# Expert phase epilogue: the last block's output copy shared by ScalarE and VectorE, and its store moved to the sync queue in two halves

A Trainium2 kernel in raw Bass, reviewed for correctness before it was run.

## The reference

~~~python
import math
import jax
import jax.numpy as jnp
from jax import lax
import numpy as np
D_MODEL = 1024
BATCH = 1
SEQ = 1024
DEPTH = 2
N_MIXERS = 2
N_SWA_LAYERS = (DEPTH + 1) // 2
N_DIFF_LAYERS = DEPTH // 2
HEAD_DIM = 64
QBLK = 128
SWA_HEADS = D_MODEL // HEAD_DIM
SWA_KV_HEADS = SWA_HEADS // 4
SWA_GROUP = SWA_HEADS // SWA_KV_HEADS
WINDOW = 128
KBLK = QBLK + 2 * WINDOW
SWA_QKV_WIDTH = (SWA_HEADS + 2 * SWA_KV_HEADS) * HEAD_DIM
DIFF_HEADS = D_MODEL // (2 * HEAD_DIM)
DIFF_VDIM = 2 * HEAD_DIM
DIFF_QKV_WIDTH = 2 * DIFF_HEADS * HEAD_DIM * 2 + DIFF_HEADS * DIFF_VDIM
N_GROUPS = 4
EXPERTS_PER_GROUP = 8
N_EXPERTS = N_GROUPS * EXPERTS_PER_GROUP
TOP_K = 2
D_EXPERT = D_MODEL // 2
MOE_BLK = 128
NORM_EPS = 1e-6
SUBLN_EPS = 1e-5
kernel_name = "hybrid_swa_diffattn_hmoe_encoder"
def rmsnorm(x, g, eps=NORM_EPS):
    xf = x.astype(jnp.float32)
    y = xf * lax.rsqrt(jnp.mean(xf * xf, axis=-1, keepdims=True) + eps)
    return y.astype(x.dtype) * g
def alibi_slopes(n_heads):
    h = jnp.arange(1, n_heads + 1, dtype=jnp.float32)
    return jnp.exp2(-8.0 * h / n_heads)
def lambda_init_fn(layer_idx):
    return 0.8 - 0.6 * math.exp(-0.3 * layer_idx)
def windowed_gqa_attention(h, w_qkv, w_o, sink):
    b, s, _ = h.shape
    nb = s // QBLK
    qkv = h @ w_qkv
    q = qkv[..., :SWA_HEADS * HEAD_DIM]
    k = qkv[..., SWA_HEADS * HEAD_DIM:(SWA_HEADS + SWA_KV_HEADS) * HEAD_DIM]
    v = qkv[..., (SWA_HEADS + SWA_KV_HEADS) * HEAD_DIM:]
    q = q.reshape(b, s, SWA_KV_HEADS, SWA_GROUP, HEAD_DIM) * (HEAD_DIM ** -0.5)
    k = k.reshape(b, s, SWA_KV_HEADS, HEAD_DIM)
    v = v.reshape(b, s, SWA_KV_HEADS, HEAD_DIM)
    pad = ((0, 0), (WINDOW, WINDOW), (0, 0), (0, 0))
    kp = jnp.pad(k, pad)
    vp = jnp.pad(v, pad)
    qb = q.reshape(b, nb, QBLK, SWA_KV_HEADS, SWA_GROUP, HEAD_DIM).transpose(1, 0, 2, 3, 4, 5)
    slopes = alibi_slopes(SWA_HEADS).reshape(SWA_KV_HEADS, SWA_GROUP)[:, :, None, None]
    sink_l = sink.astype(jnp.float32).reshape(SWA_KV_HEADS, SWA_GROUP)[:, :, None, None]
    def block(args):
        qi, i = args
        start = i * QBLK
        kb = lax.dynamic_slice_in_dim(kp, start, KBLK, axis=1)
        vb = lax.dynamic_slice_in_dim(vp, start, KBLK, axis=1)
        qpos = start + jnp.arange(QBLK)
        kpos = start - WINDOW + jnp.arange(KBLK)
        dist = jnp.abs(qpos[:, None] - kpos[None, :])
        valid = (kpos[None, :] >= 0) & (kpos[None, :] < s) & (dist <= WINDOW)
        logits = jnp.einsum('bqkgd,bskd->bkgqs', qi, kb).astype(jnp.float32)
        logits = logits - slopes * dist.astype(jnp.float32)
        logits = jnp.where(valid, logits, -jnp.inf)
        m = jnp.maximum(jnp.max(logits, axis=-1, keepdims=True), sink_l)
        p = jnp.exp(logits - m)
        denom = jnp.sum(p, axis=-1, keepdims=True) + jnp.exp(sink_l - m)
        probs = (p / denom).astype(vb.dtype)
        return jnp.einsum('bkgqs,bskd->bqkgd', probs, vb)
    out = lax.map(block, (qb, jnp.arange(nb)))
    out = out.transpose(1, 0, 2, 3, 4, 5).reshape(b, s, SWA_HEADS * HEAD_DIM)
    return out @ w_o
def differential_attention(h, w_qkv, w_o, lam, subln_g, lambda_init):
    b, s, _ = h.shape
    nb = s // QBLK
    qk_w = 2 * DIFF_HEADS * HEAD_DIM
    qkv = h @ w_qkv
    q = qkv[..., :qk_w].reshape(b, s, DIFF_HEADS, 2, HEAD_DIM) * (HEAD_DIM ** -0.5)
    k = qkv[..., qk_w:2 * qk_w].reshape(b, s, DIFF_HEADS, 2, HEAD_DIM)
    v = qkv[..., 2 * qk_w:].reshape(b, s, DIFF_HEADS, DIFF_VDIM)
    lamf = lam.astype(jnp.float32)
    lam_full = (jnp.exp(jnp.sum(lamf[0] * lamf[1])) - jnp.exp(jnp.sum(lamf[2] * lamf[3]))
                + lambda_init)
    slopes = alibi_slopes(DIFF_HEADS)[None, :, None, None, None]
    kpos = jnp.arange(s)
    qb = q.reshape(b, nb, QBLK, DIFF_HEADS, 2, HEAD_DIM).transpose(1, 0, 2, 3, 4, 5)
    def block(args):
        qi, i = args
        qpos = i * QBLK + jnp.arange(QBLK)
        dist = jnp.abs(qpos[:, None] - kpos[None, :]).astype(jnp.float32)
        logits = jnp.einsum('bqhcd,bshcd->bhcqs', qi, k).astype(jnp.float32) - slopes * dist
        a = jax.nn.softmax(logits, axis=-1)
        wmap = a[:, :, 0] - lam_full * a[:, :, 1]
        return jnp.einsum('bhqs,bshe->bqhe', wmap.astype(v.dtype), v)
    o = lax.map(block, (qb, jnp.arange(nb)))
    o = o.transpose(1, 0, 2, 3, 4).reshape(b, s, DIFF_HEADS, DIFF_VDIM)
    o = rmsnorm(o, subln_g, eps=SUBLN_EPS) * (1.0 - lambda_init)
    return o.reshape(b, s, DIFF_HEADS * DIFF_VDIM) @ w_o
def hierarchical_moe(h, w_group, b_group, w_router, b_router, w_gate, w_up, w_down):
    b, s, d = h.shape
    x2 = h.reshape(b * s, d)
    n = x2.shape[0]
    lg = (x2 @ w_group + b_group).astype(jnp.float32)
    pg_all = jax.nn.softmax(lg, axis=-1)
    g = jnp.argmax(lg, axis=-1)
    pg = jnp.take_along_axis(pg_all, g[:, None], axis=1)[:, 0]
    le = (x2 @ w_router + b_router).astype(jnp.float32).reshape(n, N_GROUPS, EXPERTS_PER_GROUP)
    le = jnp.take_along_axis(le, g[:, None, None], axis=1)[:, 0]
    pe = jax.nn.softmax(le, axis=-1)
    top_p, top_i = lax.top_k(pe, TOP_K)
    top_p = top_p / jnp.sum(top_p, axis=-1, keepdims=True)
    weights = pg[:, None] * top_p
    eid = g[:, None] * EXPERTS_PER_GROUP + top_i
    flat_e = eid.reshape(-1)
    flat_w = weights.reshape(-1)
    flat_t = jnp.arange(n * TOP_K) // TOP_K
    order = jnp.argsort(flat_e)
    se, st, sw = flat_e[order], flat_t[order], flat_w[order]
    counts = jnp.zeros((N_EXPERTS,), jnp.int32).at[flat_e].add(1)
    padded = ((counts + MOE_BLK - 1) // MOE_BLK) * MOE_BLK
    start = jnp.cumsum(counts) - counts
    pend = jnp.cumsum(padded)
    pstart = pend - padded
    dest = pstart[se] + (jnp.arange(n * TOP_K) - start[se])
    cap = n * TOP_K + N_EXPERTS * MOE_BLK
    n_blocks = cap // MOE_BLK
    slot_tok = jnp.zeros((cap,), jnp.int32).at[dest].set(st)
    slot_w = jnp.zeros((cap,), x2.dtype).at[dest].set(sw.astype(x2.dtype))
    block_e = jnp.minimum(jnp.searchsorted(pend, jnp.arange(n_blocks) * MOE_BLK, side='right'),
                          N_EXPERTS - 1)
    xs = x2[slot_tok].reshape(n_blocks, MOE_BLK, d)
    def expert_block(args):
        xb, e = args
        hid = jax.nn.silu(xb @ w_gate[e]) * (xb @ w_up[e])
        return hid @ w_down[e]
    ys = lax.map(expert_block, (xs, block_e)).reshape(cap, d)
    out = jnp.zeros_like(x2).at[slot_tok].add(ys * slot_w[:, None])
    return out.reshape(b, s, d)
def setup_inputs(seed: int = 0) -> dict:
    key = jax.random.key(seed)
    ks = jax.random.split(key, 20)
    f32 = jnp.float32
    nrm = lambda k, shape, scale: jax.random.normal(k, shape, f32) * scale
    return {
        "x": jax.random.normal(ks[0], (BATCH, SEQ, D_MODEL), f32),
        "norm_mix": 1.0 + nrm(ks[1], (DEPTH, D_MODEL), 0.02),
        "norm_ffn": 1.0 + nrm(ks[2], (DEPTH, D_MODEL), 0.02),
        "swa_w_qkv": nrm(ks[3], (N_SWA_LAYERS, D_MODEL, SWA_QKV_WIDTH), D_MODEL ** -0.5),
        "swa_w_o": nrm(ks[4], (N_SWA_LAYERS, SWA_HEADS * HEAD_DIM, D_MODEL), (SWA_HEADS * HEAD_DIM) ** -0.5),
        "swa_sink": nrm(ks[5], (N_SWA_LAYERS, SWA_HEADS), 0.5),
        "diff_w_qkv": nrm(ks[6], (N_DIFF_LAYERS, D_MODEL, DIFF_QKV_WIDTH), D_MODEL ** -0.5),
        "diff_w_o": nrm(ks[7], (N_DIFF_LAYERS, DIFF_HEADS * DIFF_VDIM, D_MODEL), (DIFF_HEADS * DIFF_VDIM) ** -0.5),
        "diff_lambda": nrm(ks[8], (N_DIFF_LAYERS, 4, HEAD_DIM), 0.1),
        "diff_subln": 1.0 + nrm(ks[9], (N_DIFF_LAYERS, DIFF_VDIM), 0.02),
        "moe_w_group": nrm(ks[10], (DEPTH, D_MODEL, N_GROUPS), D_MODEL ** -0.5),
        "moe_b_group": nrm(ks[11], (DEPTH, N_GROUPS), 0.01),
        "moe_w_router": nrm(ks[12], (DEPTH, D_MODEL, N_EXPERTS), D_MODEL ** -0.5),
        "moe_b_router": nrm(ks[13], (DEPTH, N_EXPERTS), 0.01),
        "moe_w_gate": nrm(ks[14], (DEPTH, N_EXPERTS, D_MODEL, D_EXPERT), D_MODEL ** -0.5),
        "moe_w_up": nrm(ks[15], (DEPTH, N_EXPERTS, D_MODEL, D_EXPERT), D_MODEL ** -0.5),
        "moe_w_down": nrm(ks[16], (DEPTH, N_EXPERTS, D_EXPERT, D_MODEL), D_EXPERT ** -0.5),
        "final_norm": 1.0 + nrm(ks[17], (D_MODEL,), 0.02),
    }
def reference(x, norm_mix, norm_ffn, swa_w_qkv, swa_w_o, swa_sink, diff_w_qkv, diff_w_o,
              diff_lambda, diff_subln, moe_w_group, moe_b_group, moe_w_router, moe_b_router,
              moe_w_gate, moe_w_up, moe_w_down, final_norm):
    for i in range(DEPTH):
        hn = rmsnorm(x, norm_mix[i])
        j = i // N_MIXERS
        if i % N_MIXERS == 0:
            x = x + windowed_gqa_attention(hn, swa_w_qkv[j], swa_w_o[j], swa_sink[j])
        else:
            x = x + differential_attention(hn, diff_w_qkv[j], diff_w_o[j], diff_lambda[j],
                                           diff_subln[j], lambda_init_fn(i))
        x = x + hierarchical_moe(rmsnorm(x, norm_ffn[i]), moe_w_group[i], moe_b_group[i],
                                 moe_w_router[i], moe_b_router[i], moe_w_gate[i],
                                 moe_w_up[i], moe_w_down[i])
    return rmsnorm(x, final_norm)
_drawn_inputs = setup_inputs
def setup_inputs(seed=0):
    import zlib
    import numpy as np
    out = dict(_drawn_inputs(seed))
    spreads = {}
    factors = {}
    for name, (base, spread) in spreads.items():
        noise = np.random.default_rng([zlib.crc32(name.encode()), seed]).standard_normal(out[name].shape)
        drawn = base * np.exp(spread * noise) if base else spread * noise
        out[name] = jnp.asarray(drawn.astype(out[name].dtype))
    for name, factor in factors.items():
        out[name] = (out[name] * factor).astype(out[name].dtype)
    return out
~~~

## The kernel before

This version passed the check below.

Parts that the change does not touch are left out, as marked.

~~~python
import math
from contextlib import ExitStack
import concourse.bass as bass
from concourse import mybir
F32 = mybir.dt.float32
F32R = mybir.dt.float32r
I32 = mybir.dt.int32
ALU = mybir.AluOpType
ACT = mybir.ActivationFunctionType
AX = mybir.AxisListType.X
P = 128
T = 1024
D = 1024
NT = T // P
KD = D // P
HALF = 512
HEAD = 64
Q_SCALE = HEAD ** -0.5
NORM_EPS = 1e-6
SUBLN_EPS = 1e-5
MASKED = -1e30
HALVES = (slice(0, 64), slice(64, 128))
GROUPS = 4
PER_GROUP = 8
EXPERTS = GROUPS * PER_GROUP
HIDDEN = 512
KH = HIDDEN // P
TOP_K = 2
CAP = 96
SPARE = T * TOP_K // CAP
ROWS = EXPERTS + SPARE
COLS = ROWS + 2
EXTRA = 24
STEPS = T // CAP
PIECE = KD * HIDDEN // 2
EARLY = 4
# ... lines 37 to 49 left out
class Trunk:
    def __init__(self, nc, stack):
        self.nc, self.stack, self.used = nc, stack, []
    def sem(self, name):
        handle = self.nc.alloc_semaphore(name=name)
        self.used.append(handle)
        return handle
    def lasting_sem(self, name):
        return self.nc.alloc_semaphore(name=name)
    def clear_semaphores(self):
# ... lines 60 to 71 left out
        for h in self.used:
            self.nc.release_semaphore(h)
        self.used = []
def setup(t):
    nc = t.nc
    keep = t.stack.enter_context
    t.x = keep(nc.sbuf_tensor("x_res", [P, NT, D], F32))
    t.ident = keep(nc.sbuf_tensor("ident", [P, P], F32))
    t.zero_col = keep(nc.sbuf_tensor("zero_col", [P, 1], F32))
    t.eps_col = keep(nc.sbuf_tensor("eps_col", [P, 1], F32))
    t.weight = keep(nc.sbuf_tensor("choice_weight", [P, 2, NT], F32))
# ... lines 83 to 85 left out
    t.out_slot = keep(nc.sbuf_tensor("choice_slot", [P, 2 * NT], I32))
    t.shared = keep(nc.sbuf_tensor("shared", [P, 3 * 4 * 3 * P], F32))
# ... lines 88 to 100 left out
class Router:
    def __init__(self, t, keep):
        sb = lambda what, *shape: keep(t.nc.sbuf_tensor(f"router_{what}", [P, *shape], F32))
# ... lines 104 to 114 left out
class Gain:
    def __init__(self, t, keep):
        self.b, self.loaded = keep(t.nc.sbuf_tensor("gain_b", [P, D], F32)), t.lasting_sem("gain_loaded")
# ... lines 118 to 135 left out
def gather_back(t, pool, m, into, landed):
    tt, c = divmod(m, 2)
    pool.indirect_dma_start(out=into, out_offset=None, in_=t.dram[1],
                            in_offset=bass.IndirectOffsetOnAxis(t.out_slot[:, c * NT + tt:c * NT + tt + 1], 0)).then_inc(landed, 16)
class Combined:
    def __init__(self, t, name, more=()):
# ... lines 142 to 278 left out
class Projections:
    COLS = 3 * P
# ... lines 281 to 287 left out
    def load(self, sp, step):
        raw = self.first_raw if isinstance(step, int) and step == 0 else self.raw
        at = 0
        for column, n in self.columns(step):
            sp.dma_start(raw[:, :, at:at + n], self.w_qkv[:, :, bass.ds(column, n)]).then_inc(self.loaded, 16)
            at += n
    def sync(self, sp, steps):
# ... lines 295 to 298 left out
    def high_part(self, act, step, j):
# ... lines 300 to 304 left out
        raw, cols = self.first_raw if first else self.raw, slice(j * P, (j + 1) * P)
        act.copy(self.hi[:, :, cols], raw[:, :, cols]).then_inc(self.hi_done, 1)
    def low_part(self, dve, step, j):
        first = isinstance(step, int) and step == 0
# ... lines 309 to 334 left out
class OutProjection:
# ... lines 336 to 356 left out
    def high_weights(self, act, k):
        if k == 0:
            act.wait_ge(self.projections.done, 6 * self.steps)
        self.wait_staged(act, k)
        act.copy(self.w_hi[:, k, :], self.staged(k)).then_inc(self.w_hi_done, 1)
    def low_weights(self, pool, k):
        pool.wait_ge(self.w_hi_done, k + 1)
        pool.tensor_tensor(self.w_lo[:, k, :], self.staged(k), self.w_hi[:, k, :].bitcast(F32), ALU.subtract)\
            .then_inc(self.w_lo_done, 1)
    def tensor(self, pe, tt, ks=range(KD)):
        pe.wait_ge(self.o_lo_done, 2 * tt + 2)
        for k in ks:
# ... lines 369 to 371 left out
            for n in range(2):
                if k == 0 and tt >= 2:
                    pe.wait_ge(self.added, 2 * (tt - 2) + n + 1)
                cols = slice(n * HALF, (n + 1) * HALF)
                last = three_passes(pe, self.banks[:, 2 * (tt % 2) + n, :],
                                    (self.o_hi[:, tt % 2, rows], self.o_lo[:, tt % 2, rows]),
# ... lines 378 to 380 left out
    def vector(self, dve, tt):
        self.wait_staged(dve, KD + tt)
        dve.wait_ge(self.done, tt + 1)
        for n in range(2):
            cols = slice(n * HALF, (n + 1) * HALF)
            dve.tensor_tensor(self.t.x[:, tt, cols], self.banks[:, 2 * (tt % 2) + n, :], self.staged(KD + tt)[:, cols],
                              ALU.add).then_inc(self.added, 1)
def windowed_attention(t, gain, w_qkv, w_o, sink, x_rows, args):
    nc = t.nc
    KV = 4
    QH = 4
    NQ = KV * QH
    WIN = 3 * P
# ... lines 394 to 396 left out
    TILES = sum(tiles)
    with ExitStack() as ctx:
        sb = lambda *a: ctx.enter_context(nc.sbuf_tensor(*a))
        S = ctx.enter_context(nc.psum_tensor("a0_S", [P, 4, HALF], F32))
        TO = ctx.enter_context(nc.psum_tensor("a0_TO", [P, 4, HALF], F32))
        TB, O = TO[:, 0:2, :], TO[:, 2:4, :]
# ... lines 403 to 437 left out
        with nc.Block() as block:
# ... lines 439 to 463 left out
            def _(act):
                norm.table(act)
                norm.scalar(act, [lambda j=j: projections.high_part(act, 0, j) for j in range(3)])
                def group(g, last_group):
# ... lines 468 to 476 left out
                    def turned_out(i):
                        for j in range(tiles[i]):
                            c = TILES * g + before[i] + j
                            act.wait_ge(p_turned, c + 1)
                            act.copy(pT[:, i % 2, j, :], TB[:, (before[i] + j) % 2, :]).then_inc(pT_ready, 1)
                    for o in range(6):
                        if o == 5:
                            turned_out(0)
                        act.wait_ge(proj_done, 6 * g + o + 1)
                        (j, n), out = projections.order[o], projected(o)
                        cols = slice(n * HALF, (n + 1) * HALF)
                        if j < 2:
                            for e, part in enumerate(HALVES):
                                last = act.mul(q_parts[part, 2 * j + e, cols], out[part], Q_SCALE)
                            last.then_inc(hi_ready, 1)
                        else:
                            for there in HALVES:
                                act.copy(k_hi[there, cols], out[0:64])
                            act.copy(kvT[:, cols], out).then_inc(hi_ready, 1)
                        if n == 1 and j < 2 and not last_group:
                            projections.high_part(act, g + 1, j)
# ... lines 498 to 513 left out
                def output_parts(tt):
# ... lines 515 to 517 left out
                    for b in range(2):
                        act.copy(out_proj.o_hi[:, tt % 2, b * HALF:(b + 1) * HALF].rearrange("p (k n) -> p k n", k=4),
                                 oT[:, tt, 4 * b:4 * b + 4, :]).then_inc(out_proj.o_hi_done, 1)
                with act.Fori(0, KV - 1) as g:
# ... lines 522 to 528 left out
            def _(dve):
# ... lines 530 to 541 left out
                OWN = 4 + 5 * NT
                def o_part(tt):
                    for b in range(2):
                        dve.wait_ge(out_proj.o_hi_done, 2 * tt + b + 1)
                        part = slice(b * HALF, (b + 1) * HALF)
                        dve.tensor_tensor(out_proj.o_lo[:, tt % 2, part].rearrange("p (k n) -> p k n", k=4),
                                          oT[:, tt, 4 * b:4 * b + 4, :],
                                          out_proj.o_hi[:, tt % 2, part].bitcast(F32).rearrange("p (k n) -> p k n", k=4),
                                          ALU.subtract).then_inc(out_proj.o_lo_done, 1)
                def group(g, last_group):
                    own = Step(dve, dve_own, OWN * g)
                    own(dve.tensor_copy(sink4[:, :], sinks[:, bass.ds(g * QH, QH)]))
                    def value_rows(b):
                        dve.wait_ge(v_turned, 2 * g + b + 1)
                        source = TB[:, b, :].rearrange("p (a c) -> p a c", c=P)[:, :, HEAD:P]
                        for copy in range(2):
                            last = dve.tensor_copy(v_rows[:, 4 * b:4 * b + 4, copy, :], source)
                        last.then_inc(v_rows_ready, 1)
                    def masked_scores(i):
# ... lines 561 to 583 left out
                    def heads_out(i):
                        dve.wait_ge(pv_done, 8 * g + i + 1)
                        out = O[:, i % 2, :].rearrange("p (h n) -> p h n", h=QH)
                        for e, part in enumerate((slice(0, 64), slice(64, 128))):
                            last = dve.tensor_copy(oT[part, i, bass.ds(2 * g, 2), :], out[part, e:QH:2, :])
                        last.then_inc(oT_ready, 1)
                    for o in range(6):
# ... lines 591 to 594 left out
                        (j, n), out = projections.order[o], projected(o)
                        cols = slice(n * HALF, (n + 1) * HALF)
                        for e, part in enumerate(HALVES):
                            if j < 2:
# ... lines 599 to 640 left out
            def _(pe):
                AHEAD, REST = {6: range(0, 2), 7: range(2, 3)}, range(3, KD)
# ... lines 643 to 730 left out
def route(t, name, layer, moe):
    nc = t.nc
    NL = GROUPS + EXPERTS
    PAD = EXPERTS // 2
    PARTS = ((0, NT // 2), (NT // 2, NT))
    with ExitStack() as ctx:
        sb = lambda *a: ctx.enter_context(nc.sbuf_tensor(*a))
        ps = lambda *a: ctx.enter_context(nc.psum_tensor(*a))
        turn_banks = ps(f"{name}_T", [P, 4, HALF], F32)
        L_ps = ps(f"{name}_L", [P, 2, HALF], F32)
        turned = lambda tt: turn_banks[:, 2 * (tt % 2):2 * (tt % 2) + 2, :].rearrange("p b (k n) -> p (b k) n", k=4)
        R_ps = ps(f"{name}_R", [P, HALF], F32)
        C_ps = moe.spare_ps
        table_ps, owner_ps = L_ps[0:CAP, 0, 0:EXPERTS], L_ps[0:1, 1, 0:P]
# ... lines 745 to 793 left out
        with nc.Block(no_gpsimd_drain=True) as block:
# ... lines 795 to 820 left out
            def _(act):
                def logits_out(part):
                    a, b = PARTS[part]
                    act.wait_ge(logits_done, b)
                    act.copy(lT[:, a * P:b * P], L_ps[0:NL, part, :]).then_inc(lT_ready, 1)
                for tt in range(NT):
                    if tt:
# ... lines 828 to 833 left out
                    if tt >= 2:
                        act.wait_ge(logits_done, tt - 1)
                    act.copy(xT[:, tt % 2, :, :], turned(tt)).then_inc(xT_ready, 1)
                    act.wait_ge(squared, tt + 1)
                    act.activation(rms[:, tt:tt + 1], ssq[:, tt:tt + 1], ACT.Sqrt, bias=t.eps_col[:, :],
# ... lines 839 to 1032 left out
def differential_attention(t, w_qkv, w_o, lambda_init, x_rows, args):
    nc = t.nc
    HEADS = 8
    VD = 2 * HEAD
    QK = HEADS * 2 * HEAD
    SPAN = 2 * T - P
    with ExitStack() as ctx:
        sb = lambda *a: ctx.enter_context(nc.sbuf_tensor(*a))
        S = ctx.enter_context(nc.psum_tensor("a1_S", [P, 4, HALF], F32))
        TO = ctx.enter_context(nc.psum_tensor("a1_TO", [P, 4, HALF], F32))
        TB, O = TO[:, 0:2, :], TO[:, 2:4, :]
# ... lines 1044 to 1080 left out
        with nc.Block() as block:
# ... lines 1082 to 1101 left out
            def _(act):
# ... lines 1103 to 1109 left out
                def head(h, last_head):
# ... lines 1111 to 1118 left out
                    def output_square(i):
                        act.wait_ge(o_ready, NT * h + i + 1)
                        if i >= 1:
                            act.wait_ge(o_squared, NT * h + i)
                        act.activation(o_square, o_rows[:, i, bass.ds(h, 1), :].rearrange("p a b -> p (a b)"), ACT.Square,
                                       bias=t.zero_col[:, :], accum_out=o_ss[:, i, bass.ds(h, 1)]).then_inc(o_squared, 1)
                    for o in range(6):
                        act.wait_ge(proj_done, 6 * h + o + 1)
                        (j, n), out = projections.order[o], projected(o)
                        cols = slice(n * HALF, (n + 1) * HALF)
                        if j == 0:
                            for c, part in enumerate(HALVES):
                                last = act.mul(q_parts[part, c, cols], out[part], Q_SCALE)
                            last.then_inc(hi_ready, 1)
                        elif j == 1:
                            for c, part in enumerate(HALVES):
                                for there in HALVES:
                                    last = act.copy(k_hi[there, c, cols], out[part])
                            last.then_inc(hi_ready, 1)
                        else:
                            act.copy(vT[:, cols], out).then_inc(vT_ready, 1)
                            act.wait_ge(v_turned, 2 * h + n + 1)
                            act.copy(v_rows[:, 4 * n:4 * n + 4, :], TB[:, n, :].rearrange("p (a b) -> p a b", b=VD))\
                               .then_inc(v_rows_ready, 1)
                        if n == 1 and j < 2 and not last_head:
# ... lines 1144 to 1149 left out
                    for i in range(NT):
# ... lines 1151 to 1161 left out
                        for b in range(2):
                            act.wait_ge(m_turned, 2 * n + b + 1)
                            act.copy(mixT[:, i % 2, b * HALF:(b + 1) * HALF], TB[:, b, :]).then_inc(mixT_ready, 1)
                        if last_head and i == NT - 1:
                            output_parts(0)
# ... lines 1167 to 1177 left out
                def output_parts(tt):
                    for b in range(2):
                        act.wait_ge(o_turned, 2 * tt + b + 1)
                        if tt >= 2:
                            act.wait_ge(out_proj.done, tt - 1)
                        act.activation(out_proj.o_hi[:, tt % 2, b * HALF:(b + 1) * HALF], o_banks(tt)[:, b, :], ACT.Copy,
                                       scale=sub_g[:, :]).then_inc(out_proj.o_hi_done, 1)
                with act.Fori(0, HEADS - 1) as h:
# ... lines 1186 to 1190 left out
            def _(dve):
# ... lines 1192 to 1210 left out
                OWN = 2 * NT + 1
                def head(h, last_head):
# ... lines 1213 to 1238 left out
                    def head_out(i):
                        dve.wait_ge(pv_done, NT * h + i + 1)
                        dve.tensor_scalar(o_rows[:, i, bass.ds(h, 1), :].rearrange("p a b -> p (a b)"), O[:, i % 2, 0:VD],
                                          inv2[:, i % 4, 0:1], None, ALU.mult).then_inc(o_ready, 1)
                    for o in range(6):
                        (j, n), out = projections.order[o], projected(o)
                        if j < 2:
                            dve.wait_ge(hi_ready, 4 * h + o + 1)
                        cols = slice(n * HALF, (n + 1) * HALF)
                        for c, part in enumerate(HALVES):
                            if j == 0:
# ... lines 1250 to 1287 left out
                def o_part(tt):
                    for b in range(2):
                        dve.wait_ge(out_proj.o_hi_done, 2 * tt + b + 1)
                        part = slice(b * HALF, (b + 1) * HALF)
                        dve.scalar_tensor_tensor(out=out_proj.o_lo[:, tt % 2, part], in0=o_banks(tt)[:, b, :], scalar=sub_g[:, :],
                                                 in1=out_proj.o_hi[:, tt % 2, part].bitcast(F32),
# ... lines 1294 to 1307 left out
            def _(pe):
                REST = range(4, KD)
                def head(h, first_head, last_head):
# ... lines 1311 to 1319 left out
                    def head_scores(i):
                        n = NT * h + i
                        for c in range(2):
                            if i >= 1:
                                pe.wait_ge(biased, 2 * (n - 1) + c + 1)
                            for b in range(2):
                                for k_part in (k_hi, k_lo):
                                    last = pe.matmul(S[:, 2 * c + b, :], q_parts[:, c, i * P:(i + 1) * P],
                                                     k_part[:, c, b * HALF:(b + 1) * HALF],
                                                     start=(k_part is k_hi), stop=(k_part is k_lo))
                            last.then_inc(scores, 1)
# ... lines 1331 to 1392 left out
def final_norm(t, out):
    nc = t.nc
    BUFS = 8
    with ExitStack() as ctx:
        sb = lambda *a: ctx.enter_context(nc.sbuf_tensor(*a))
# ... lines 1398 to 1438 left out
class Experts:
    def __init__(self, t, name, w_gate, w_up, w_down, dram, ctx):
        nc = t.nc
        sb = lambda *a: ctx.enter_context(nc.sbuf_tensor(*a))
        self.t, self.name = t, name
        self.weights = (w_gate, w_up, w_down)
        self.hn_rows, self.out_rows = dram
        self.raw = [sb(f"{name}_raw_gate", [P, KD * HIDDEN], F32), t.shared[:, 0:KD * HIDDEN],
                    sb(f"{name}_raw_down", [P, KD * HIDDEN], F32)]
# ... lines 1448 to 1450 left out
        s = lambda what: t.sem(f"{name}_{what}")
        self.gathered = t.lasting_sem(f"{name}_gathered")
        names = ("gate", "up", "down")
        self.raw_loaded = [[s(f"{w}_loaded_{piece}") for piece in range(2)] for w in names]
# ... lines 1455 to 1461 left out
        self.spare_ps = ctx.enter_context(nc.psum_tensor(f"{name}_spare", [P, HALF], F32))
# ... lines 1463 to 1465 left out
    def load(self, sp, w, piece, expert, to=None):
# ... lines 1467 to 1469 left out
        rows = self.weights[w][expert].rearrange("(p k) n -> p (k n)", k=k) if isinstance(expert, int) else \
            self.weights[w][bass.ds(expert, 1)].rearrange("e (p k) n -> p (e k n)", k=k)
        sp.dma_start(self.raw[to][:, cut], rows[:, cut]).then_inc(self.raw_loaded[to][piece], 16)
    def high_part(self, act, w, piece):
        cut = slice(piece * PIECE, (piece + 1) * PIECE)
        act.copy(self.hi[w][:, cut], self.raw[w][:, cut]).then_inc(self.hi_done[w], 1)
    def low_part(self, eng, w, b, piece):
        eng.wait_ge(self.hi_done[w], 2 * b + piece + 1)
# ... lines 1478 to 1480 left out
    def gather(self, pool, rows):
        pool.indirect_dma_start(out=self.xg[:, :], out_offset=None, in_=self.hn_rows,
                                in_offset=bass.IndirectOffsetOnAxis(rows, 0)).then_inc(self.gathered, 16)
    def run(self, load_next):
        t, nc, name = self.t, self.t.nc, self.name
        with ExitStack() as ctx:
            sb = lambda *a: ctx.enter_context(nc.sbuf_tensor(*a))
            ps = lambda *a: ctx.enter_context(nc.psum_tensor(*a))
            self.hi.append(sb(f"{name}_hi_down", [P, KH * D], F32R))
            self.lo.append(sb(f"{name}_lo_down", [P, KH * D], F32R))
            hi, lo, lo_done = self.hi, self.lo, self.lo_done
            in_down = lambda a, n: lo[2][:, a:a + 2 * NT * n].rearrange("p (c n) -> p c n", n=n)
            extra_place_hot, extra_token_hot = in_down(0, CAP), in_down(2 * NT * CAP, EXTRA)
            extra_row_hot = in_down(2 * NT * (CAP + EXTRA), EXTRA)
            pick, xg, gathered = sb(f"{name}_pick", [CAP, 1], I32), self.xg, self.gathered
            x_hi, x_lo = sb(f"{name}_x_hi", [P, KD * CAP], F32R), sb(f"{name}_x_lo", [P, KD * CAP], F32R)
            gated = sb(f"{name}_gated", [CAP, HIDDEN], F32)
            hid = sb(f"{name}_hid", [CAP, HIDDEN], F32)
            h_hi, h_lo = sb(f"{name}_h_hi", [P, KH * CAP], F32R), sb(f"{name}_h_lo", [P, KH * CAP], F32R)
            y = sb(f"{name}_y", [CAP, D], F32)
            G, U, HT = ps(f"{name}_G", [P, HALF], F32), ps(f"{name}_U", [P, HALF], F32), ps(f"{name}_HT", [P, HALF], F32)
            Y, XT = ps(f"{name}_Y", [P, 2, HALF], F32), ps(f"{name}_XT", [P, 2, HALF], F32)
            s = lambda what: t.sem(f"{name}_{what}")
            gate_done, up_done, down_done = s("gate_done"), s("up_done"), s("down_done")
            picked, x_turned, x_hi_done, x_lo_done = s("picked"), s("x_turned"), s("x_hi"), s("x_lo")
            gated_done, hid_done, h_turned, h_hi_done, h_lo_done = s("gated"), s("hid"), s("h_turned"), s("h_hi"), s("h_lo")
            pick_seen, fourth_asked = s("pick_seen"), s("fourth_asked")
            extra_hot, extra_listed, extra_tabled, extra_ready, weighed = s("extra_hot"), s("extra_listed"), s("extra_tabled"), s("extra_ready"), s("weighed")
            extra_ps = self.spare_ps[0:CAP, 0:EXTRA]
            y_copied, y_stored = s("y_copied"), t.lasting_sem(f"{name}_y_stored")
            def steady_blocks(eng):
                return eng.value_load(self.control[0:1, 0:1], min_val=EXPERTS - 3, max_val=ROWS - 3)
            def in_turn(eng, step):
                last = steady_blocks(eng) + 2
                step(0, True, False)
                step(1, False, False)
                with eng.Fori(2, last) as b:
                    step(b, False, False)
                step(last, False, True)
                return last
            with nc.Block(no_gpsimd_drain=True) as block:
                @block.sync
                def _(sp):
                    def load(w, piece, b, expert):
                        sp.wait_ge(lo_done[w], 2 * b + piece - 1)
                        self.load(sp, w, piece, expert)
                    def expert_of(b):
                        return sp.value_load(self.control[0:1, bass.ds(b + 1, 1)], min_val=0, max_val=EXPERTS - 1)
                    last = steady_blocks(sp) + 2
                    for w in range(2):
                        for piece in range(2):
                            load(w, piece, 1, 1)
                    second = expert_of(2)
                    for w in range(2):
                        for piece in range(2):
                            load(w, piece, 2, second)
                    for piece in range(2):
                        load(2, piece, 1, 1)
                    with sp.Fori(2, last) as b:
                        following, expert = expert_of(b + 1), expert_of(b)
                        for w in range(2):
                            for piece in range(2):
                                load(w, piece, b + 1, following)
                        for piece in range(2):
                            load(2, piece, b, expert)
                    expert = expert_of(last)
                    for piece in range(2):
                        sp.wait_ge(lo_done[0], 2 * last + 1 + piece)
                        self.load(sp, 2, piece, expert, 0)
                    load_next(sp)
                @block.gpsimd
                def _(pool):
                    def gather_first(b):
                        pool.wait_ge(x_turned, 2 * b)
                        self.gather(pool, self.table[:, b:b + 1])
                    def gather(b):
                        pool.wait_ge(gathered, 16 * b)
                        pool.tensor_copy(pick[:, :], self.table[:, b:b + 1] if isinstance(b, int) else self.table[:, bass.ds(b, 1)])\
                            .then_inc(picked, 1)
                        pool.wait_ge(x_turned, 2 * b)
                        wait_apart(pool, picked, b - 3, pick_seen)
                        self.gather(pool, pick[:, :])
                    def store(b):
                        pool.wait_ge(y_copied, b + 1)
                        rows = self.out_rows.rearrange("(r c) n -> r c n", c=CAP)
                        pool.dma_start(rows[b] if isinstance(b, int) else rows[bass.ds(b, 1)].rearrange("r c n -> (r c) n"),
                                       y[:, :]).then_inc(y_stored, 16)
                    last = steady_blocks(pool) + 2
                    for b in range(1, 4):
                        gather_first(b)
                    pool.memset(pick[:, :], 0).then_inc(fourth_asked, 1)
                    pool.wait_ge(fourth_asked, 1)
                    store(0)
                    pool.wait_ge(extra_ready, 1)
                    with pool.Fori(2, last - 1) as b:
                        gather(b + 2)
                        store(b - 1)
                    for b in (last - 2, last - 1, last):
                        store(b)
                    wait_apart(pool, y_stored, 16 * (last + 1), pick_seen)
                    for m in range(EARLY):
                        gather_back(t, pool, m, t.first_back[m], t.first_gathered[m])
                def times(pe, out, left, right, K, N, piece):
                    (l_hi, l_lo), (r_hi, r_lo) = left, right
                    for k in range(piece * K // 2, (piece + 1) * K // 2):
                        rows = slice(k * CAP, (k + 1) * CAP)
                        for n in range(N // HALF):
                            cols = slice(k * N + n * HALF, k * N + (n + 1) * HALF)
                            pe.matmul(out[n], l_hi[:, rows], r_hi[:, cols], start=(k == 0), stop=False)
                            pe.matmul(out[n], l_lo[:, rows], r_hi[:, cols], start=False, stop=False)
                            last = pe.matmul(out[n], l_hi[:, rows], r_lo[:, cols], start=False, stop=(k == K - 1))
                    return last
                @block.tensor
                def _(pe):
                    def turn_x(b):
                        pe.wait_ge(gathered, 16 * (b + 1))
                        wait_count(pe, x_lo_done, 2 * b)
                        for half in range(2):
                            for k in range(4):
                                kk = 4 * half + k
                                last = pe.transpose(XT[:, half, k * CAP:(k + 1) * CAP], xg[:, kk * P:(kk + 1) * P],
                                                    t.ident[0:CAP, 0:CAP])
                            last.then_inc(x_turned, 1)
                    def turn_h(b):
# ... lines 1605 to 1610 left out
                    def down(b, last=False):
# ... lines 1612 to 1614 left out
                        for piece in range(2):
                            pe.wait_ge(lo_done[w], 2 * b + piece + (3 if last else 1))
                            times(pe, (Y[0:CAP, 0, :], Y[0:CAP, 1, :]), (h_hi, h_lo), (hi[w], lo[w]), KH, D, piece)\
                                .then_inc(down_done, 1)
                    def step(b, first, last):
                        if not first:
# ... lines 1621 to 1648 left out
                def _(act):
                    def split(w, b, piece, first=False):
                        act.wait_ge(self.raw_loaded[w][piece], 16 * (b + 1))
                        if not first:
                            act.wait_ge((gate_done, up_done, down_done)[w], 2 * b + piece - 1)
                        self.high_part(act, w, piece)
                    def x_part(b):
                        for half in range(2):
                            act.wait_ge(x_turned, 2 * b + half + 1)
                            act.copy(x_hi[:, half * 4 * CAP:(half + 1) * 4 * CAP], XT[:, half, 0:4 * CAP]).then_inc(x_hi_done, 1)
                    def h_part(b):
                        act.wait_ge(h_turned, b + 1)
                        act.copy(h_hi[:, :], HT[:, 0:KH * CAP]).then_inc(h_hi_done, 1)
                    def y_part(b):
                        act.wait_ge(down_done, 2 * b + 2)
                        wait_count(act, y_stored, 16 * b)
                        act.copy(y[:, :].rearrange("q (n m) -> q n m", n=2), Y[0:CAP, :, :]).then_inc(y_copied, 1)
                    def step(b, first, last):
                        if first:
                            split(0, b + 1, 0)
                        act.wait_ge(gate_done, 2 * b + 2)
                        wait_count(act, hid_done, b)
                        act.activation(gated[:, :], G[0:CAP, :], ACT.Silu, bias=t.zero_col[0:CAP, :]).then_inc(gated_done, 1)
                        if not first:
                            h_part(b - 1)
                            split(0, b + 1, 0)
                        split(0, b + 1, 1)
                        if not last:
                            split(1, b + 1, 0)
                            x_part(b + 1)
                            split(1, b + 1, 1)
                        if not (first or last):
                            split(2, b, 0)
                        if not first:
                            y_part(b - 1)
                        if not (first or last):
                            split(2, b, 1)
                    x_part(0)
                    split(2, 0, 0, True)
                    split(2, 0, 1, True)
                    last = in_turn(act, step)
                    h_part(last)
                    y_part(last)
                @block.vector
                def _(dve):
                    def x_part(b):
                        for half in range(2):
                            dve.wait_ge(x_hi_done, 2 * b + half + 1)
                            cut = slice(half * 4 * CAP, (half + 1) * 4 * CAP)
                            dve.tensor_tensor(x_lo[:, cut], XT[:, half, 0:4 * CAP], x_hi[:, cut].bitcast(F32), ALU.subtract)\
                               .then_inc(x_lo_done, 1)
                    def h_part(b):
                        dve.wait_ge(h_hi_done, b + 1)
                        dve.tensor_tensor(h_lo[:, :], HT[:, 0:KH * CAP], h_hi[:, :].bitcast(F32), ALU.subtract)\
                           .then_inc(h_lo_done, 1)
                    def gate_times_up(b):
                        dve.wait_ge(gated_done, b + 1)
                        dve.wait_ge(up_done, 2 * b + 2)
                        dve.tensor_tensor(hid[:, :].rearrange("q (k p) -> q p k", k=KH), gated[:, :]
                                          .rearrange("q (p k) -> q p k", k=KH), U[0:CAP, :]
                                          .rearrange("q (p k) -> q p k", k=KH), ALU.mult).then_inc(hid_done, 1)
                    def first_step():
                        for piece in range(2):
                            self.low_part(dve, 0, 1, piece)
                        x_part(1)
                        gate_times_up(0)
                        for piece in range(2):
# ... lines 1716 to 1743 left out
                            self.low_part(dve, 2, b, 0)
                            self.low_part(dve, 2, b, 1)
                        if isinstance(b, int) and b == 1:
                            choice_weights()
                    def extra_hots():
                        own = Step(dve, extra_listed)
                        over_slots = lambda a, n: a.unsqueeze(2).broadcast_to((P, 2 * NT, n))
                        own(dve.tensor_tensor(extra_row_hot, over_slots(self.row[:, :], EXTRA),
                                              self.count_up[:, EXPERTS:EXPERTS + EXTRA].unsqueeze(1).broadcast_to((P, 2 * NT, EXTRA)),
                                              ALU.is_equal))
                        own(dve.tensor_tensor(extra_token_hot, extra_row_hot.bitcast(F32), over_slots(self.token[:, :], EXTRA), ALU.mult))
                        own(dve.scalar_tensor_tensor(out=self.slot_of_row[:, :], in0=self.row[:, :], scalar=float(CAP),
                                                     in1=self.place[:, :], op0=ALU.mult, op1=ALU.add))
                        dve.tensor_copy(t.out_slot[:, :], self.slot_of_row[:, :])
                        dve.tensor_tensor(extra_place_hot, self.place[:, :].unsqueeze(2).broadcast_to((P, 2 * NT, CAP)),
                                          self.count_up[:, :].unsqueeze(1).broadcast_to((P, 2 * NT, CAP)), ALU.is_equal)\
                           .then_inc(extra_hot, 1)
                    x_part(0)
                    self.low_part(dve, 0, 0, 1)
                    for piece in range(2):
                        self.low_part(dve, 1, 0, piece)
                    extra_hots()
                    last = in_turn(dve, step)
                    h_part(last)
def mixture(t, name, args, layer, load_next):
    with ExitStack() as ctx:
        moe = Experts(t, name, args["moe_w_gate"][layer], args["moe_w_up"][layer], args["moe_w_down"][layer],
                      t.dram, ctx)
        route(t, f"{name}r", layer, moe)
        moe.run(load_next)
def program(nc, args, out, stages=99):
    with ExitStack() as stack:
        t = Trunk(nc, stack)
        dram = lambda n, shape, dt: nc.dram_tensor(n, shape, dt, kind="Internal").ap()
        t.dram = (dram("hn_rows", (T, D), F32), dram("out_rows", (ROWS * CAP, D), F32))
        setup(t)
        if stages >= 1:
            windowed_attention(t, args["norm_mix"][0:1, :], args["swa_w_qkv"][0], args["swa_w_o"][0],
                               args["swa_sink"][0:1, :], args["x"][0], args)
        if stages >= 2:
            def for_attention(sp):
                t.gain.load(sp, args["norm_mix"][1:2, :])
                load_lambda(t, sp, args["diff_lambda"][0], args["diff_subln"][0])
            mixture(t, "m0", args, 0, for_attention)
            t.clear_semaphores()
        if stages >= 3:
            differential_attention(t, args["diff_w_qkv"][0], args["diff_w_o"][0], 0.8 - 0.6 * math.exp(-0.3), dram("x_rows", (T, D), F32), args)
        if stages >= 4:
            mixture(t, "m1", args, 1, lambda sp: t.gain.load(sp, args["final_norm"].unsqueeze(0)))
# ... lines 1793 to 1801 left out
_INS = ("x", "norm_mix", "norm_ffn", "swa_w_qkv", "swa_w_o", "swa_sink", "diff_w_qkv", "diff_w_o", "diff_lambda",
        "diff_subln", "moe_w_group", "moe_b_group", "moe_w_router", "moe_b_router", "moe_w_gate", "moe_w_up",
        "moe_w_down", "final_norm")
def kernel(**inputs):
# ... lines 1806 to 1810 left out
    for name in _INS:
        a = np.ascontiguousarray(inputs[name])
        arrays[f"in_{name}_dram"] = a
        args[name] = nc.dram_tensor(f"in_{name}_dram", a.shape, mybir.dt.from_np(a.dtype), kind="ExternalInput").ap()
    out = nc.dram_tensor("out_0_dram", (1, T, D), F32, kind="ExternalOutput").ap()
# ... lines 1816 to 1819 left out
~~~

## The change

The change shortens the tail of the expert phase. ScalarE and VectorE each evacuate one PSUM bank of the last block's `Y` into half of `y`, instead of ScalarE copying both banks. The sync engine then stores the two 512-column halves to `out_rows` as they become ready, using the hardware descriptor path, while Pool stores only the earlier blocks. Pool waits for both halves on `last_stored` before it starts the early gathers.

~~~diff
--- before.py
+++ after.py
@@ -1507,8 +1507,9 @@
             pick_seen, fourth_asked = s("pick_seen"), s("fourth_asked")
             extra_hot, extra_listed, extra_tabled, extra_ready, weighed = s("extra_hot"), s("extra_listed"), s("extra_tabled"), s("extra_ready"), s("weighed")
             extra_ps = self.spare_ps[0:CAP, 0:EXTRA]
             y_copied, y_stored = s("y_copied"), t.lasting_sem(f"{name}_y_stored")
+            last_half, last_stored = s("last_half"), t.lasting_sem(f"{name}_last_stored")
             def steady_blocks(eng):
                 return eng.value_load(self.control[0:1, 0:1], min_val=EXPERTS - 3, max_val=ROWS - 3)
             def in_turn(eng, step):
                 last = steady_blocks(eng) + 2
@@ -1547,8 +1548,13 @@
                     for piece in range(2):
                         sp.wait_ge(lo_done[0], 2 * last + 1 + piece)
                         self.load(sp, 2, piece, expert, 0)
                     load_next(sp)
+                    out = self.out_rows.rearrange("(r c) n -> r c n", c=CAP)[bass.ds(last, 1)].rearrange("r c n -> (r c) n")
+                    sp.wait_ge(last_half, 1)
+                    sp.dma_start(out[:, 0:HALF], y[:, 0:HALF]).then_inc(last_stored, 16)
+                    sp.wait_ge(last_half, 2)
+                    sp.dma_start(out[:, HALF:D], y[:, HALF:D]).then_inc(last_stored, 16)
                 @block.gpsimd
                 def _(pool):
                     def gather_first(b):
                         pool.wait_ge(x_turned, 2 * b)
@@ -1574,11 +1580,12 @@
                     pool.wait_ge(extra_ready, 1)
                     with pool.Fori(2, last - 1) as b:
                         gather(b + 2)
                         store(b - 1)
-                    for b in (last - 2, last - 1, last):
+                    for b in (last - 2, last - 1):
                         store(b)
-                    wait_apart(pool, y_stored, 16 * (last + 1), pick_seen)
+                    wait_apart(pool, y_stored, 16 * last, pick_seen)
+                    pool.wait_ge(last_stored, 32)
                     for m in range(EARLY):
                         gather_back(t, pool, m, t.first_back[m], t.first_gathered[m])
                 def times(pe, out, left, right, K, N, piece):
                     (l_hi, l_lo), (r_hi, r_lo) = left, right
@@ -1687,9 +1694,11 @@
                     split(2, 0, 0, True)
                     split(2, 0, 1, True)
                     last = in_turn(act, step)
                     h_part(last)
-                    y_part(last)
+                    act.wait_ge(down_done, 2 * last + 2)
+                    act.wait_ge(y_stored, 16 * last)
+                    act.copy(y[:, 0:HALF], Y[0:CAP, 0, :]).then_inc(last_half, 1)
                 @block.vector
                 def _(dve):
                     def x_part(b):
                         for half in range(2):
@@ -1764,8 +1773,11 @@
                         self.low_part(dve, 1, 0, piece)
                     extra_hots()
                     last = in_turn(dve, step)
                     h_part(last)
+                    dve.wait_ge(down_done, 2 * last + 2)
+                    dve.wait_ge(y_stored, 16 * last)
+                    dve.tensor_copy(y[:, HALF:D], Y[0:CAP, 1, :]).then_inc(last_half, 1)
 def mixture(t, name, args, layer, load_next):
     with ExitStack() as ctx:
         moe = Experts(t, name, args["moe_w_gate"][layer], args["moe_w_up"][layer], args["moe_w_down"][layer],
                       t.dram, ctx)
~~~

## The check

The check is the build for the chip, then a run in the instruction-level simulator with its race detector on. The run must end, and the outputs must be finite and agree with the reference within bounds. The ways it can end:

A. it passes
B. a data race: two accesses to the same memory (SBUF, PSUM or DRAM) that nothing orders, a PSUM bank conflict among them
C. a semaphore race: a wait that different increments can meet, or an increment or clear that is not ordered with a wait and can change what the wait sees
D. deadlock or hang: instructions wait on each other for ever, whether the build finds the cycle, the simulator stops, or the run times out
E. NaN or inf turns up in an output or on the way
F. wrong values: finite, but they differ from the reference by more than the check allows
G. a read of memory that was never written or still holds another tile's data, or an access out of bounds
H. the build refuses the kernel: no space, an operand or instruction that the hardware rules do not allow, or a check of the builder such as low-precision accumulation
I. the chip stops the program with an error

## The review, before the run

**`last_half` (least trusted).** Two engines increment it. ScalarE does `act.copy(y[:, 0:HALF], Y[0:CAP, 0, :]).then_inc(last_half, 1)`. VectorE does `dve.tensor_copy(y[:, HALF:D], Y[0:CAP, 1, :]).then_inc(last_half, 1)`.

Both are released by the same conditions, `down_done >= 2 * last + 2` and `y_stored >= 16 * last`. Nothing orders one copy after the other.

SP runs `sp.wait_ge(last_half, 1)` and then stores `y[:, 0:HALF]`, which only ScalarE writes. The count goes 0, 1, 2, and the value 1 names no particular engine.

- If ScalarE is first, the store is sound.
- If VectorE is first, SP passes on VectorE's increment and the DMA reads columns 0:512 while ScalarE may still be writing them. It could then ship block `last-1`'s values.

By the cycle table in the Trainium skill's "VectorE: DVE Perf Modes", 512 fp32 columns from PSUM take about (172+512)/1.2 = 570 ns on ScalarE and (120+512)/0.96 = 658 ns on VectorE. The likely timing therefore favours the intended order and the values may be right. Timing is not ordering, though, and a detector that examines which increments can meet a wait has two unordered candidates here.

The complaint about the semaphore comes at the wait or the increments. The second wait, `last_half >= 2`, needs both increments and is sound. Two semaphores, or one wait for 2 before both stores, would close the gap.

The surrounding code avoids this pattern. `raw_loaded` has one semaphore per piece, `first_gathered[m]` one per gather, and the serial counters `y_stored` and `gathered` wait for each step before the next.

**`last_stored`.** Two DMAs add 16 each. The only wait is `pool.wait_ge(last_stored, 32)`, the full sum, so the order of landing does not matter. Safe.

**`y_stored`.** Pool now stores blocks 0 to `last-1`: `store(0)`, the loop's `store(b - 1)` for b from 2 to last-2, then `last-2` and `last-1`. That is `last` stores and 16*last, which matches Pool's, ScalarE's and VectorE's waits. Safe.

**`y_copied`.** `y_part` runs for 0 to `last-1`, giving `last` increments. `store(last-1)` needs `last`. Safe.

**Reuse of `y`.** Both final writers wait for `y_stored >= 16 * last`, so block `last-1`'s store has finished reading. That store itself waited for ScalarE's full-width copy, so VectorE's write follows the earlier ScalarE write. Safe.

**PSUM `Y`.** It is `[P, 2, HALF]` F32, so each half is one 2 KiB bank. ScalarE reads bank 0 and VectorE bank 1, both after PE's final `down_done`. Different banks do not collide, per the skill's "PSUM — Partial Sum Buffer". Safe.

**Deadlock.** VectorE waits for `down_done` only after `h_part(last)`, which is what PE needs from it. SP's new waits come after its weight loads and `load_next`. Pool waits on SP, and SP does not wait on Pool except through copies gated by already issued stores. No cycle.

**DRAM index and build.** `last` is `control + 2`, between 31 and 52, and ROWS = 32 + 21 = 53. The `bass.ds(last, 1)` view with rearrange is the form Pool's `store` used, and column slicing after it is the form `load` uses. Both sides are F32 `[96, 512]`, so a plain HWDGE copy is legal.

**Lifetime.** Pool's wait for 32 keeps the Block open until both DMAs from `y` are done, and orders the early gathers after the full `out_rows` write. Safe.

**Numerics and written bytes.** Both copies are fp32 and together cover all 1024 columns. Unchanged.

Chances: A 0.10, B 0.12, C 0.72, D 0.02, E 0.005, F 0.015, G 0.005, H 0.01, I 0.005.
Forecast: C

## The result

The version failed with a semaphore race.

~~~text
SemaphoreRace: SP (I-10525) waits for semaphore $217 m0_last_half >= 1, which can be met by Activation (I-5091) (incremented it to 1) and also by DVE (I-5248) (incremented it to 2): on hardware the wait may pass after either.
~~~

## The repair

A later version passed the same check. Against the failing version:

~~~diff
--- before.py
+++ after.py
@@ -1502,19 +1502,19 @@
             Y, XT = ps(f"{name}_Y", [P, 2, HALF], F32), ps(f"{name}_XT", [P, 2, HALF], F32)
             s = lambda what: t.sem(f"{name}_{what}")
             gate_done, up_done, down_done = s("gate_done"), s("up_done"), s("down_done")
             picked, x_turned, x_hi_done, x_lo_done = s("picked"), s("x_turned"), s("x_hi"), s("x_lo")
             gated_done, hid_done, h_turned, h_hi_done, h_lo_done = s("gated"), s("hid"), s("h_turned"), s("h_hi"), s("h_lo")
             pick_seen, fourth_asked = s("pick_seen"), s("fourth_asked")
             extra_hot, extra_listed, extra_tabled, extra_ready, weighed = s("extra_hot"), s("extra_listed"), s("extra_tabled"), s("extra_ready"), s("weighed")
             extra_ps = self.spare_ps[0:CAP, 0:EXTRA]
             y_copied, y_stored = s("y_copied"), t.lasting_sem(f"{name}_y_stored")
-            last_half, last_stored = s("last_half"), t.lasting_sem(f"{name}_last_stored")
+            last_left, last_right, last_stored = s("last_left"), s("last_right"), t.lasting_sem(f"{name}_last_stored")
             def steady_blocks(eng):
                 return eng.value_load(self.control[0:1, 0:1], min_val=EXPERTS - 3, max_val=ROWS - 3)
             def in_turn(eng, step):
                 last = steady_blocks(eng) + 2
                 step(0, True, False)
                 step(1, False, False)
                 with eng.Fori(2, last) as b:
                     step(b, False, False)
                 step(last, False, True)
@@ -1544,21 +1544,21 @@
                                 load(w, piece, b + 1, following)
                         for piece in range(2):
                             load(2, piece, b, expert)
                     expert = expert_of(last)
                     for piece in range(2):
                         sp.wait_ge(lo_done[0], 2 * last + 1 + piece)
                         self.load(sp, 2, piece, expert, 0)
                     load_next(sp)
                     out = self.out_rows.rearrange("(r c) n -> r c n", c=CAP)[bass.ds(last, 1)].rearrange("r c n -> (r c) n")
-                    sp.wait_ge(last_half, 1)
+                    sp.wait_ge(last_left, 1)
                     sp.dma_start(out[:, 0:HALF], y[:, 0:HALF]).then_inc(last_stored, 16)
-                    sp.wait_ge(last_half, 2)
+                    sp.wait_ge(last_right, 1)
                     sp.dma_start(out[:, HALF:D], y[:, HALF:D]).then_inc(last_stored, 16)
                 @block.gpsimd
                 def _(pool):
                     def gather_first(b):
                         pool.wait_ge(x_turned, 2 * b)
                         self.gather(pool, self.table[:, b:b + 1])
                     def gather(b):
                         pool.wait_ge(gathered, 16 * b)
                         pool.tensor_copy(pick[:, :], self.table[:, b:b + 1] if isinstance(b, int) else self.table[:, bass.ds(b, 1)])\
@@ -1691,19 +1691,19 @@
                         if not (first or last):
                             split(2, b, 1)
                     x_part(0)
                     split(2, 0, 0, True)
                     split(2, 0, 1, True)
                     last = in_turn(act, step)
                     h_part(last)
                     act.wait_ge(down_done, 2 * last + 2)
                     act.wait_ge(y_stored, 16 * last)
-                    act.copy(y[:, 0:HALF], Y[0:CAP, 0, :]).then_inc(last_half, 1)
+                    act.copy(y[:, 0:HALF], Y[0:CAP, 0, :]).then_inc(last_left, 1)
                 @block.vector
                 def _(dve):
                     def x_part(b):
                         for half in range(2):
                             dve.wait_ge(x_hi_done, 2 * b + half + 1)
                             cut = slice(half * 4 * CAP, (half + 1) * 4 * CAP)
                             dve.tensor_tensor(x_lo[:, cut], XT[:, half, 0:4 * CAP], x_hi[:, cut].bitcast(F32), ALU.subtract)\
                                .then_inc(x_lo_done, 1)
                     def h_part(b):
@@ -1770,19 +1770,19 @@
                     x_part(0)
                     self.low_part(dve, 0, 0, 1)
                     for piece in range(2):
                         self.low_part(dve, 1, 0, piece)
                     extra_hots()
                     last = in_turn(dve, step)
                     h_part(last)
                     dve.wait_ge(down_done, 2 * last + 2)
                     dve.wait_ge(y_stored, 16 * last)
-                    dve.tensor_copy(y[:, HALF:D], Y[0:CAP, 1, :]).then_inc(last_half, 1)
+                    dve.tensor_copy(y[:, HALF:D], Y[0:CAP, 1, :]).then_inc(last_right, 1)
 def mixture(t, name, args, layer, load_next):
     with ExitStack() as ctx:
         moe = Experts(t, name, args["moe_w_gate"][layer], args["moe_w_up"][layer], args["moe_w_down"][layer],
                       t.dram, ctx)
         route(t, f"{name}r", layer, moe)
         moe.run(load_next)
 def program(nc, args, out, stages=99):
     with ExitStack() as stack:
         t = Trunk(nc, stack)
~~~

## Why

**The fault.** In the failing version two engines increment one semaphore and a wait for a partial count treats the first increment as ScalarE's. The producers are:

- ScalarE: `act.copy(y[:, 0:HALF], Y[0:CAP, 0, :]).then_inc(last_half, 1)`
- VectorE: `dve.tensor_copy(y[:, HALF:D], Y[0:CAP, 1, :]).then_inc(last_half, 1)`

The consumer is SP, which runs `sp.wait_ge(last_half, 1)` and then stores `y[:, 0:HALF]`. ScalarE alone writes those columns for the last block.

Both copies are released by the same two conditions, `down_done` at `2 * last + 2` and `y_stored` at `16 * last`. ScalarE does not wait for VectorE here, nor VectorE for ScalarE. The semaphore goes from 0 to 1 to 2, and either engine may supply the first step.

**How the message arises.** In the simulated run Activation incremented `m0_last_half` to 1 and DVE incremented it to 2. The tool reports that SP's wait for 1 "can be met by Activation (I-5091) (incremented it to 1) and also by DVE (I-5248) (incremented it to 2)". So the simulated order was the intended one. The refusal concerns the other order, which nothing in the program excludes.

In that order VectorE raises the count to 1, SP passes, and the DMA reads columns 0 to 511 of `y` with no ordering against ScalarE's write of them. `y` still holds block `last - 1` there until ScalarE writes, so old rows could go to `out_rows`.

The second wait, `sp.wait_ge(last_half, 2)`, needs both increments. Its meaning does not depend on their order. The message does not name it.

**The repair.** `last_half` is split into `last_left` and `last_right`. ScalarE's copy increments `last_left`, VectorE's copy increments `last_right`, and each engine increments its semaphore once in a run of the expert phase. SP waits for `last_left >= 1` before the left store and for `last_right >= 1` before the right store.

Each wait can now be met only by the copy that wrote the columns the following DMA reads. This cures the fault and does not merely silence the check: the missing link between ScalarE's write and SP's left-half read now exists whichever engine finishes first.

All five edited places belong to this one renaming: the allocation, the two waits and the two increments. The moved store, the plain waits on `y_stored`, Pool's `wait_apart(pool, y_stored, 16 * last, pick_seen)` and `pool.wait_ge(last_stored, 32)` stand unchanged in the version that passed. The message names none of them. `last_stored` also takes two increments, from two DMAs, but its only wait is for the full sum.

**Not settled.** The tool stopped on the semaphore, so nothing shows what values the failing version would have produced. The message names the `m0` phase only. The same code runs again under `m1`, and no report on that is shown. Waiting once for `last_half >= 2` before both stores would also give the wait one meaning, at the price of holding back the left store (not run).

## On a chip

It could do harm on a chip: if VectorE finishes first, SP's store may send columns 0 to 511 of the previous block's `y` as the last block's output, with no error raised by the code. This rests on the code, on the tool's statement that "on hardware the wait may pass after either", and on the Trainium skill's "Trainium Architecture — The Big Picture", by which engines run in parallel and are ordered only through semaphores. No chip run is shown.

## The review in hindsight

The review was right in cause and letter. The step that decided it was to list both increments of `last_half`, see that they share the same release conditions and that "Nothing orders one copy after the other", and then ask which columns SP reads after a count of 1.

Its estimate of 570 ns for ScalarE against 658 ns for VectorE agrees with the order in the message, Activation to 1 and DVE to 2. It did not take that likely order as safety, which is why the forecast did not drift to a pass.

It also kept the two waits on `last_half` apart, doubting the first and clearing the second, and it cleared `last_stored` because its wait is for the whole sum. The repair leaves `last_stored` as it was. Of the two cures it named, the separate semaphores are the one that was run; the single wait for 2 was not.

## What to carry to other kernels

When work is split between two engines that report on one semaphore, check every wait for less than the full sum: a count says how many have finished, not which. Give each producer its own semaphore if the consumer starts on one part early; a shared count with a wait only for the total, as with `last_stored` here, passed the check. A simulated order that happens to be the intended one is no defence, since this run was refused with the increments in that order.
